# A change to a kernel

A Trainium2 kernel in Tile. Each change is traced through the code before it is run; then its result is given, and at the end why.

## The inputs

From the reference program:

~~~python
D_MODEL = 1024
BATCH = 1
SEQ = 512
DEPTH = 1
CHUNK = 64
Q_BLOCK = 128
D_A = D_MODEL // 2
N_A = 64
H_A = D_A // N_A
LORA_W = max(32, int(round(1.8 * D_A ** 0.5 / 32)) * 32)
LORA_A = max(32, int(round(1.8 * D_A ** 0.5 / 32)) * 32)
LORA_G = max(32, int(round(0.6 * D_A ** 0.8 / 32)) * 32)
LNX_EPS = 64e-5
D_B = D_MODEL // 2
HD_B = 64
H_B = D_B // HD_B
D_FF = ((8 * D_MODEL // 3 + 255) // 256) * 256
RMS_EPS = 1e-6
SHIFT_COLS = 3 * D_A + LORA_W + LORA_A + LORA_G
FOX_COLS = 3 * D_B + H_B
IN_COLS = SHIFT_COLS + FOX_COLS + 2 * D_MODEL
kernel_name = "rwkv7_fox_gated_macaron_block"
_drawn_inputs = setup_inputs
def setup_inputs(seed: int = 0) -> dict:
    key = jax.random.key(seed)
    ks = jax.random.split(key, 28)
    L = DEPTH
    f32 = jnp.float32
    def nrm(k, shape, scale):
        return jax.random.normal(k, shape, f32) * scale
    def gain(k, shape):
        return 1.0 + 0.05 * jax.random.normal(k, shape, f32)
    return {
        "x": nrm(ks[0], (BATCH, SEQ, D_MODEL), 1.0),
        "ffn1_norm": gain(ks[1], (L, D_MODEL)),
        "ffn1_w1": nrm(ks[2], (L, D_MODEL, D_FF), D_MODEL ** -0.5),
        "ffn1_w3": nrm(ks[3], (L, D_MODEL, D_FF), D_MODEL ** -0.5),
        "ffn1_w2": nrm(ks[4], (L, D_FF, D_MODEL), D_FF ** -0.5),
        "mix_norm": gain(ks[5], (L, D_MODEL)),
        "w_in": nrm(ks[6], (L, D_MODEL, IN_COLS), D_MODEL ** -0.5),
        "shift_mu": jax.random.uniform(ks[7], (L, SHIFT_COLS), f32),
        "rwkv_w0": jax.random.uniform(ks[8], (L, D_A), f32, -6.5, -1.5),
        "rwkv_w_up": nrm(ks[9], (L, LORA_W, D_A), 0.5 * LORA_W ** -0.5),
        "rwkv_a0": nrm(ks[10], (L, D_A), 0.1),
        "rwkv_a_up": nrm(ks[11], (L, LORA_A, D_A), LORA_A ** -0.5),
        "rwkv_g_up": nrm(ks[12], (L, LORA_G, D_A), LORA_G ** -0.5),
        "rwkv_k_k": 0.85 + 0.05 * jax.random.normal(ks[13], (L, D_A), f32),
        "rwkv_k_a": gain(ks[14], (L, D_A)),
        "rwkv_r_k": nrm(ks[15], (L, H_A, N_A), 0.1),
        "rwkv_lnx_g": gain(ks[16], (L, D_A)),
        "rwkv_lnx_b": nrm(ks[17], (L, D_A), 0.02),
        "rwkv_proj": nrm(ks[18], (L, D_A, D_MODEL), D_A ** -0.5),
        "fox_f_bias": 2.0 + 0.5 * jax.random.normal(ks[19], (L, H_B), f32),
        "fox_q_norm": gain(ks[20], (L, HD_B)),
        "fox_k_norm": gain(ks[21], (L, HD_B)),
        "fox_proj": nrm(ks[22], (L, D_B, D_MODEL), D_B ** -0.5),
        "w_out": nrm(ks[23], (L, D_MODEL, D_MODEL), D_MODEL ** -0.5),
        "ffn2_norm": gain(ks[24], (L, D_MODEL)),
        "ffn2_w1": nrm(ks[25], (L, D_MODEL, D_FF), D_MODEL ** -0.5),
        "ffn2_w3": nrm(ks[26], (L, D_MODEL, D_FF), D_MODEL ** -0.5),
        "ffn2_w2": nrm(ks[27], (L, D_FF, D_MODEL), D_FF ** -0.5),
        "final_norm": gain(jax.random.fold_in(key, 99), (D_MODEL,)),
    }
def setup_inputs(seed=0):
    import zlib
    import numpy as np
    out = dict(_drawn_inputs(seed))
    spreads = {}
    factors = {'rwkv_w_up': 8.0,
     'rwkv_a0': 5.371,
     'rwkv_k_k': 4.188,
     'rwkv_k_a': 3.855,
     'rwkv_lnx_g': 4.191,
     'rwkv_lnx_b': 8.0,
     'fox_q_norm': 7.86,
     'fox_k_norm': 8.0,
     'ffn2_norm': 3.047}
    for name, (base, spread) in spreads.items():
        noise = np.random.default_rng([zlib.crc32(name.encode()), seed]).standard_normal(out[name].shape)
        drawn = base * np.exp(spread * noise) if base else spread * noise
        out[name] = __import__('jax').numpy.asarray(drawn.astype(out[name].dtype))
    for name, factor in factors.items():
        out[name] = (out[name] * factor).astype(out[name].dtype)
    return out
~~~

## The kernel

This version passes the check below. Parts that the changes do not touch are left out, as marked.

~~~python
import math
from contextlib import ExitStack
import concourse.bass as bass
import concourse.tile as tile
from concourse import mybir
from concourse.masks import make_identity
from concourse._compat import with_exitstack
F32 = mybir.dt.float32
F32R = mybir.dt.float32r
BF16 = mybir.dt.bfloat16
AF = mybir.ActivationFunctionType
ALU = mybir.AluOpType
AX = mybir.AxisListType
PSUM = bass.MemoryType.PSUM
DRAM = bass.MemoryType.DRAM
P = 128
T = 512
D = 1024
KD = D // P
# ... lines 20 to 22 left out
NP = DA // P
C = 32
NC = T // C
# ... lines 26 to 50 left out
):
    nc = tc.nc
    dve, act, pool, pe = nc.vector, nc.scalar, nc.gpsimd, nc.tensor
    cp = ctx.enter_context(tc.tile_pool(name="cp", bufs=1))
    xp = ctx.enter_context(tc.tile_pool(name="xp", bufs=1))
    wp = ctx.enter_context(tc.tile_pool(name="wp", bufs=2))
    tp = ctx.enter_context(tc.tile_pool(name="tp", bufs=4))
    pm = ctx.enter_context(tc.tile_pool(name="pm", bufs=2, space=PSUM))
    pr = ctx.enter_context(tc.tile_pool(name="pr", bufs=3, space=PSUM))
    pf = ctx.enter_context(tc.tile_pool(name="pf", bufs=3, space=PSUM))
    dp = ctx.enter_context(tc.tile_pool(name="dp", bufs=1, space=DRAM))
# ... lines 62 to 64 left out
    def tmp(name, shape=(P, T), dt=F32, tag="t", **kw):
        return tp.tile(list(shape), dt, tag=tag, name=name, **kw)
    ident = cp.tile([P, P], F32, name="ident")
# ... lines 68 to 91 left out
    def load_raw(aps, kt, n, raw=None, keep=False):
        if raw is None:
            raw = wp.tile([P, kt, n], F32, tag="raw", name="raw", bufs=4)
# ... lines 95 to 100 left out
    def split_w(raw, kt, n, eng=None, own=None):
        if own is None:
            hi = wp.tile([P, kt, n], F32R, tag="whi", name="whi", bufs=2)
# ... lines 104 to 112 left out
        return split_w(load_raw(aps, kt, n, keep=keep), kt, n, eng, own)
    def mm3(ps, whi, wlo, xhi, xlo, first, last, keep=False):
# ... lines 115 to 124 left out
    def halved(src):
        hi, lo = tmp("shi", dt=F32R), tmp("slo", dt=F32R)
        marks["cast"] = act.copy(hi[:], src)
        dve.tensor_tensor(lo[:], src, hi[:].bitcast(F32), op=ALU.subtract)
        return hi, lo
    def summed(ps, mat, parts):
        for i, part in enumerate(parts):
# ... lines 132 to 146 left out
    class Norm:
# ... lines 148 to 151 left out
        def scale(s, c, eng=None):
# ... lines 153 to 162 left out
        def square(s, c, eng=None):
# ... lines 164 to 166 left out
            else:
                sq = tmp("sq")
# ... lines 169 to 180 left out
        def sums(s):
            s.ps = bank("ssum", pr)
            return summed(s.ps[:], onesr, s.parts)
        def root(s):
            ln = tmp("rln")
            ln_act(ln[:], s.ps[:], bias=epsr[:, 0:1], scale=1.0 / D)
            s.rstd = xp.tile([P, T], F32, tag="rstd", name="rstd")
            act.activation(s.rstd[:], ln[:], AF.Exp, scale=-0.5)
        def finish(s):
            s.gather()
            s.sums()
            s.root()
        def cols(s, ps, whi, wlo, m, holes=(), ks=range(KD)):
            mms = []
            for k in ks:
                with tc.issue_after(holes.pop(0).ins) if holes else ExitStack():
                    mms.append(mm3(ps, whi[:, k, 0:m], wlo[:, k, 0:m], s.hi[k][:], s.lo[k][:], k == 0, k == KD - 1))
# ... lines 198 to 207 left out
    gtp = bank("gtp", pr)
    pe.transpose(gtp[:, 0:8], g1, ident[0:8, 0:8])
    dve.tensor_copy(par[:, 0:8], gtp[:, 0:8])
    nrm = Norm(PAR_FFN1)
    with tc.tile_pool(name="x0", bufs=1) as x0:
        keep = tc.keep_in_program_order
# ... lines 214 to 225 left out
        def turn(c):
            xtps[c] = bank("xtp", pr)
            for b in range(NB):
                keep(pe.transpose(xtps[c][:, b * P:(b + 1) * P], xin[c // 2][:, b, (c % 2) * P:(c % 2 + 1) * P], ident[:]))
        def copy(c):
            keep(act.copy(xT[c][:], xtps[c][:]))
        def part(c, lo, eng=dve):
# ... lines 233 to 237 left out
            elif eng is act:
                keep(act.activation(hi[:], xT[c][:], AF.Copy, scale=g))
            else:
                keep(dve.tensor_scalar(hi[:], xT[c][:], g, None, op0=ALU.mult))
        def cut(i, lo):
# ... lines 243 to 245 left out
            return keep(act.copy(hi_[:], wraw[i][:]))
# ... lines 247 to 254 left out
        copy(0)
        cut(0, False)
        copy(1)
        part(0, False)
        part(0, True)
        cut(0, True)
        part(1, False, act)
# ... lines 262 to 266 left out
        part(1, True)
        for n in range(3):
            product(0, 1, n)
        copy(2)
        copy(3)
        part(2, False)
        part(2, True)
# ... lines 274 to 280 left out
        part(3, False, act)
        part(3, True)
        for n in range(3):
            product(0, 3, n)
        copy(4)
        copy(5)
        part(4, False)
        part(4, True)
# ... lines 289 to 293 left out
        part(5, False, act)
        part(5, True)
        for n in range(3):
            product(0, 5, n)
        copy(6)
        copy(7)
        part(6, False)
        part(6, True)
# ... lines 302 to 304 left out
        part(7, False, act)
        cut(2, True)
        part(7, True)
# ... lines 308 to 317 left out
        first.append([i.ins for i in (hi3, lo3, done)])
        with tc.issue_after(hi3.ins), tc.issue_after(lo3.ins):
# ... lines 320 to 322 left out
    tc.keep_in_program_order(pin)
# ... lines 324 to 331 left out
    def masks():
        pool.memset(gmask[:], 1.0)
        for b in range(4):
            for j, strict in ((0, ALU.is_gt), (1, ALU.is_ge)):
                v = gmask[b * 32:(b + 1) * 32, j, :]
                pool.affine_select(out=v, in_=v, compare_op=strict, fill=0.0, base=0,
                                   pattern=[[1, C]], channel_multiplier=-1)
# ... lines 339 to 364 left out
    def place_params():
        ptp = bank("ptp")
        pe.transpose(ptp[:, 0:PAR_N], rows, ident[0:PAR_N, 0:PAR_N])
# ... lines 368 to 376 left out
    class Seven:
        def __init__(s, nrm, w1, w3, hp, store, place, own, area, both, half, mid, out):
# ... lines 379 to 382 left out
            s.dh, s.dl = [half[:, i * T:(i + 1) * T] for i in range(2)]
# ... lines 384 to 387 left out
        def sums(s, n):
# ... lines 389 to 392 left out
            for k, c in ks:
                dve.tensor_tensor(e1[:, c], x[k][:, 0:H], x[k][:, H:T], op=ALU.subtract)
                act.activation(e3[:, c], x[k + 4][:, H:T], AF.Copy, scale=pc(g + k + 4))
                act.activation(e1[:, c], e1[:, c], AF.Copy, scale=pc(g + k))
# ... lines 397 to 400 left out
            for i, e in enumerate((e1, e2, e3, e4)):
                hi, lo = [s.hp.tile([P, T], F32R, name=f"e{i}{n}{t}", tag=tags[2 * i + j]) for j, t in enumerate("hl")]
                sign = -1.0 if i == 1 else 1.0
                if i == 1:
                    act.activation(hi[:], e, AF.Copy, scale=-1.0)
                else:
                    act.copy(hi[:], e)
                dve.scalar_tensor_tensor(lo[:], e, sign, f32(hi[:]), op0=ALU.mult, op1=ALU.subtract)
                s.E[i].append((hi, lo))
# ... lines 410 to 417 left out
        def cast(s, dst, src):
            keep(act.copy(dst, src))
# ... lines 420 to 424 left out
            return [wp.tile([P, KD, P], F32R, tag=t, name=t, bufs=2) for t in ("whi", "wlo")]
        def add(s, to, a, b):
            keep(dve.tensor_tensor(to, a, b, op=ALU.add))
        def run(s, j, kind, nxt):
# ... lines 429 to 462 left out
            else:
# ... lines 464 to 468 left out
                def c2():
                    new["p"].append(s.pair())
# ... lines 471 to 473 left out
            a_, sa, h = tmp("fa"), tmp("fs"), tmp("fh")
# ... lines 475 to 478 left out
            rstd = s.nrm.rstd
# ... lines 480 to 485 left out
            if kind == "S":
                mine = s.ready.pop(j)
# ... lines 488 to 506 left out
                ar = dv(a_[:], a_[:], rstd[:], ALU.mult)
# ... lines 508 to 535 left out
            else:
                tiles = s.ready.pop(j)["p"]
                pa, pb = bank("pa"), bank("pb", pr)
                def fa():
                    keep(dve.tensor_tensor(a_[:], pa[:], rstd[:], op=ALU.mult))
# ... lines 541 to 565 left out
        def last(s):
# ... lines 567 to 569 left out
    keep = tc.keep_in_program_order
    def ffn(nrm, w1, w3, w2, nxt, during=(), first=None, final=None, seven=None):
        with tc.tile_pool(name="hp", bufs=1) as hp:
            hh, hl, done = [], [], []
            def store(hi, lo):
                hh.append(hi)
                hl.append(lo)
            def place_h(j):
                got = []
                for i in "hl":
                    n = 2 * (j - 10) + (i == "l")
                    pool_, tag = (rtp, f"{seven['stream']}{n}") if 0 <= n < KD else (hp, f"h{i}{j}")
                    got.append(pool_.tile([P, T], F32R, name=f"h{i}{j}", tag=tag))
# ... lines 583 to 590 left out
            def evacuate():
                while done:
                    j, pa, pb = done.pop(0)
                    a = tmp("fa")
                    dve.tensor_tensor(a[:], pa[:], nrm.rstd[:], op=ALU.mult)
                    sa = tmp("fs")
                    gate_ = act.activation(sa[:], a[:], AF.Silu)
                    b = pb
                    if not seven:
                        b = tmp("fb")
                        dve.tensor_tensor(b[:], pb[:], nrm.rstd[:], op=ALU.mult)
                    h = tmp("fh")
# ... lines 603 to 610 left out
            for j in range(KF):
                c0 = j * P
                if sv and seven["from"] <= j < seven["to"]:
# ... lines 614 to 617 left out
                    if j == seven["to"] - 1:
                        sv.last()
# ... lines 620 to 625 left out
                else:
                    pa = bank("pa", pf if early else pm)
                    pb = bank("pb", pr)
                    gates = []
                    got = sv.ready.pop(j)["p"] if sv and j in sv.ready else (None, None)
                    for ps, w, ready in ((pa, w1, got[0]), (pb, w3, got[1])):
                        with ExitStack() as order:
                            for i in behind if early else ():
                                order.enter_context(tc.issue_after(i))
                            mms = nrm.cols(ps[:], *(ready or load_w([(0, w[0][:, c0:c0 + P])], KD, P)), P, gates)
                        if early and w is w1:
                            with tc.issue_after(mms[-1].ins):
                                total = nrm.sums()
# ... lines 639 to 641 left out
                if j == 0:
                    nrm.gather()
                    if not first:
                        nrm.sums()
                        nrm.root()
                if j in during:
                    with tc.issue_after(pin.ins):
                        during[j]()
                done.append((j, pa, pb))
                if nrm.rstd is not None:
                    evacuate()
                for n in range(2):
                    if sv and j == seven["sums"][n]:
                        with ExitStack() as order:
                            for i in sv.end if first else ():
                                order.enter_context(tc.issue_after(i.ins))
                            sv.sums(n)
                if sv and j == seven["sums"][1]:
# ... lines 660 to 663 left out
            for m in range(KD - (final is not None)):
# ... lines 665 to 670 left out
                if sv:
                    o = tmp("fo")
                    dve.tensor_tensor(o[:], ps[:], nrm.rstd[:], op=ALU.mult)
                dve.scalar_tensor_tensor(xT[m][:], o[:], 0.5, xT[m][:], op0=ALU.mult, op1=ALU.add)
                nxt(m)
            if final is not None:
                m = KD - 1
                quarters = [(k0, min(4, KF - k0)) for k0 in range(0, KF, 4)]
                ws = [load_w([(0, w2[0][k0 * P:(k0 + kn) * P, m * P:(m + 1) * P])], kn, P, own=i)
                      for i, (k0, kn) in enumerate(quarters)]
                for h in range(2):
# ... lines 682 to 688 left out
                    if sv:
                        o = tmp("fo")[:, 0:T // 2]
                        dve.tensor_tensor(o, ps[:, 0:T // 2], nrm.rstd[:, cols], op=ALU.mult)
                    dve.scalar_tensor_tensor(xT[m][:, cols], o, 0.5, xT[m][:, cols], op0=ALU.mult, op1=ALU.add)
                    final(h)
    mix = Norm(PAR_MIX)
    xsave = dp.tile([KD, P, T], F32, name="xsave")
    def mix_add(c):
        nc.gpsimd.dma_start(xsave[c], xT[c][:])
        mix.add(c)
    def early_places(hp):
        return (hp.tile([P, 4 * T], F32, name="wsum")[:], hp.tile([P, 4 * T], F32R, name="wtwo")[:],
                hp.tile([P, D], F32R, name="wone")[:], xp.tile([P, T], F32, name="mid", tag="acc", bufs=2)[:], tmp("gate")[:])
    ffn(nrm, ffn1_w1, ffn1_w3, ffn1_w2, mix_add, {2: load_params, 19: masks, 20: place_params}, first,
        seven={"fast": (5, 6, 8, 9, 11, 12, 14, 15, 17), "from": 4, "to": 18, "sums": (1, 2), "own": 4, "stream": "xT", "places": early_places, "after": None})
# ... lines 704 to 707 left out
    with ExitStack() as mx:
        rp = mx.enter_context(tc.tile_pool(name="rp", bufs=1))
        sctx = ExitStack()
        sp = sctx.enter_context(tc.tile_pool(name="sp", bufs=1))
        G = [[sp.tile([P, NC, 2, C], F32, name=f"G{p}{q}", tag=f"G{p}{q}") for q in range(2)] for p in range(NP)]
        BKs = [sp.tile([P, NC, 2, C], F32, name=f"BK{p}", tag=f"BK{p}") for p in range(NP)]
        def duo(tag, name, dt=F32):
            return sp.tile([P, 2, T], dt, name=name, tag=tag)
# ... lines 716 to 718 left out
        Tall = sp.tile([P, 2 * C * C], F32, name="Tall", tag="Tall")
# ... lines 720 to 727 left out
        def shifted(o, src, rows, mu):
            act.activation(o[0:rows, :], src[0:rows, :], AF.Copy, scale=omu[0:rows, mu - PAR_MU:mu - PAR_MU + 1])
            dve.scalar_tensor_tensor(o[0:rows, 1:T], src[0:rows, 0:T - 1], pc(mu)[0:rows, :], o[0:rows, 1:T],
                                     op0=ALU.mult, op1=ALU.add)
        mix.gather()
        psa, psg = bank("pl"), bank("pl")
        mms = mix.cols(psa[0:72, :], *load_w([(0, W[:, COL_W:COL_W + 64]), (64, W[:, COL_F:COL_F + 8])], KD, 72), 72)
        wg = load_w(win(COL_G, 96), KD, 96)
        with tc.issue_after(mms[-1].ins):
            mms = mix.cols(psg[0:96, :], *wg, 96, ks=range(2))
        with tc.issue_after(mms[-1].ins):
            total = mix.sums()
        with tc.issue_after(total.ins):
            mix.cols(psg[0:96, :], *wg, 96, ks=range(2, KD))
        mix.root()
        tc.keep_in_program_order(act.preload_act_table_set("sigmoid_and_others"))
        rc = rp.tile([P, NB], F32, name="rc")
        rps = bank("rct", pr)
        for b in range(NB):
            pe.transpose(rps[:, b * P:(b + 1) * P], mix.rstd[:, b * P:(b + 1) * P], ident[:])
        dve.tensor_copy(rc[:], rps[:, 0:T:P])
        la = rp.tile([P, T], F32, name="la", tag="la")
        lg = tmp("lg")
        lgsave = dp.tile([96, T], F32, name="lgsave")
        fz = la
        def normed(ps, rows=P):
            u = tmp("u")
            dve.tensor_tensor(u[0:rows, :], ps[0:rows, :], mix.rstd[0:rows, :], op=ALU.mult)
            return u
        u = normed(psa, 72)
        shifted(la, u, 64, PAR_MUA)
        dve.tensor_scalar(fz[64:72, :], u[64:72, :], pc(PAR_F)[64:72, :], None, op0=ALU.add)
        u = normed(psg, 96)
        shifted(lg, u, 96, PAR_MUG)
        act.activation(la[0:32, :], la[0:32, :], AF.Tanh)
# ... lines 763 to 765 left out
        act.copy(lw[q0], la[q0, :])
        act.copy(lw[q2], la[q0, :])
        dve.tensor_tensor(lw[q1], la[q0, :], f32(lw[q0]), op=ALU.subtract)
        act.copy(lx[q1], la[q1, :])
        act.copy(lx[q0], la[q1, :])
        dve.tensor_tensor(lx[q2], la[q1, :], f32(lx[q1]), op=ALU.subtract)
        zslots = [h for g in G[3] for h in (g[:, 0:8], g[:, 8:16])] + [BKs[3][:, 0:8], BKs[3][:, 8:16]]
        zslots = [h.rearrange("p c a t -> p (c a t)") for h in zslots] + spare[0:2]
        za = []
        for p in range(NP):
            za.append((zslots[2 * p], zslots[2 * p + 1]))
            for i, (w_, x_, par0, o) in enumerate(((uw, lw, PAR_W0, zslots[2 * p]), (ux, lx, PAR_A0, zslots[2 * p + 1]))):
                ps = bank("pz", (pr, pf)[i])
                pe.matmul(ps[:], w_[0:96, p * P:(p + 1) * P], x_[0:96, :], start=True, stop=True)
                tc.keep_in_program_order(act.activation(o, ps[:], AF.Sigmoid, bias=pc(par0 + p)))
        logs = tc.keep_in_program_order(act.preload_act_table_set("natural_log_exp_and_others"))
# ... lines 782 to 784 left out
        t2 = pctx.enter_context(tc.tile_pool(name="t2", bufs=1, side="right"))
        cmask = t2.tile([P, T], F32, name="cmask")
        pool.memset(cmask[:], 1.0)
        pool.memset(cmask[:].rearrange("p (c t) -> p c t", t=C)[:, :, 0:1], 0.0)
        Ld = dp.tile([P, C, C], F32, name="Ld")
        Td = dp.tile([P, C, C], F32, name="Td")
        V4 = rp.tile([P, NP, T], F32, name="V4", tag="V4")
        vs = [V4[:, p] for p in range(NP)]
        bsave = dp.tile([NP, P, T], F32, name="bsave")
        ch = lambda t: t[:].rearrange("p (c t) -> p c t", t=C)
        alt = {"Pi": Tall[:, 0:T], "kk": Tall[:, T:2 * T], "Pp": Tall[:, 2 * T:2 * T + NC * (C + 1)]}
        def prep(name, p, n=T):
            if p % 2 == 0:
                return alt[name]
            t = t2.tile([P, n], F32, name=name, tag=name)
            return t[:]
        def work(name, dt=F32):
            late = name in ("kka", "rk", "bon")
            return t2.tile([P, T], dt, name=name, tag="sb" if late else "sa", bufs=3 if late else 5)
        def column(c0, p, o, mu):
            ps = bank("pk")
            mms = mix.cols(ps[:], *load_w(win(c0 + p * P), KD, P), P)
            u = t2.tile([P, T], F32, name="u", tag="u", bufs=3)
            dve.tensor_tensor(u[:], ps[:], mix.rstd[:], op=ALU.mult)
            shifted(o, u, P, PAR_MU + mu + p)
            return mms
        gsave = dp.tile([2 * KD, P, T], F32, name="gsave")
        def plain_gate(m):
            ps = bank("pgt")
            mms = mix.cols(ps[:], *load_w(win(COL_GA + m * P), KD, P), P)
            g = xp.tile([P, T], F32, tag="acc", name="gs", bufs=2)
            if m < NP:
                dve.tensor_tensor(g[:], ps[:], mix.rstd[:], op=ALU.mult)
            else:
                act.copy(g[:], ps[:])
            nc.gpsimd.dma_start(gsave[m], g[:])
            return mms
        def step(p):
            if p % 3 == 0:
                k, r = spare[2], spare[3]
            else:
                k, r = [t2.tile([P, T], F32, name=f"{n}{p}")[:] for n in "kr"]
            v = vs[p]
            cz, a = za[p]
            BK = BKs[p]
            column(DA, p, k, 4)
            kk = prep("kk", p)
            act.activation(kk[:], k[:], AF.Copy, scale=pc(PAR_KK + p))
            sq = work("ksq")
            act.activation(sq[:], kk[:], AF.Square)
            hi, lo = work("khi", F32R), work("klo", F32R)
            split(hi[:], lo[:], sq[:])
            t = work("kt")
            act.activation(t[:], a[:], AF.Identity, bias=nka[:, p:p + 1], scale=pc(PAR_KA + p))
            dve.scalar_tensor_tensor(k[:], t[:], 1.0, k[:], op0=ALU.add, op1=ALU.mult)
            dve.tensor_tensor_scan(cz[:], cmask[:], cz[:], initial=0.0, op0=ALU.mult, op1=ALU.add)
            Pp = prep("Pp", p, NC * (C + 1)).rearrange("p (c t) -> p c t", t=C + 1)
            pool.memset(Pp[:, :, 0:1], 1.0)
            Pi = prep("Pi", p)
            with tc.issue_after(logs.ins):
                act.activation(Pi[:], cz[:], AF.Exp, scale=DEC)
                act.activation(Pp[:, :, 1:C + 1], ch(cz), AF.Exp, scale=-DEC)
            pool.tensor_copy(PC[:, p, :], Pp[:, :, C])
# ... lines 848 to 850 left out
            with tc.issue_after(mms[2].ins):
# ... lines 852 to 855 left out
            with tc.issue_after(logs.ins):
                act.activation(rn[:], rn[:], AF.Ln, bias=tiny[:, 0:1])
            act.activation(rn[:], rn[:], AF.Exp, scale=-0.5)
# ... lines 859 to 862 left out
            for q in range(2):
                s = slice(q * 64, (q + 1) * 64)
                dve.scalar_tensor_tensor(G[p][q][s, :, 0, :], ch(kk)[s], -1.0, Pp[s, :, 0:C],
                                         op0=ALU.mult, op1=ALU.mult)
            for q in range(2):
                s = slice(q * 64, (q + 1) * 64)
                dve.tensor_tensor(G[p][q][s, :, 1, :], ch(r)[s], Pp[s, :, 1:C + 1], op=ALU.mult)
            column(2 * DA, p, v, 8)
            mms = plain_gate(p)
            gps = [pr.tile([P, 8, 2, C], F32, tag="b", name="gp") for _ in range(2)]
            for a_ in range(2):
                with tc.issue_after(mms[5].ins):
# ... lines 875 to 881 left out
                for q in range(2):
                    g = (a_ + q) % 2
                    o = slice((1 - q) * 64, (2 - q) * 64)
                    dve.tensor_tensor(
                        G[p][q][o, g * 8:(g + 1) * 8].rearrange("p c a t -> p c (a t)"),
                        gps[g][o].rearrange("p c a t -> p c (a t)"),
                        gmask[o].rearrange("p a t -> p (a t)").unsqueeze(1).broadcast_to([64, 8, 2 * C]),
                        op=ALU.mult)
            for q in range(2):
                r0 = (1 - q) * 64
                un = (q * NP + p) * NC
                nc.gpsimd.dma_start(Ld[un:un + NC].rearrange("c s t -> s c t"), G[p][q][r0:r0 + C, :, 0, :])
                pool.memset(G[p][q][r0:r0 + C, :, 0, :], 0.0)
            rk = work("rk")
            dve.scalar_tensor_tensor(rk[:], r[:], pc(PAR_RK + p), k[:], op0=ALU.mult, op1=ALU.mult)
            ps = bank("pn", pr)
            hi, lo = work("rhi", F32R), work("rlo", F32R)
            split(hi[:], lo[:], rk[:])
            with tc.issue_after(gm.ins):
# ... lines 901 to 909 left out
        t2 = fctx.enter_context(tc.tile_pool(name="fx", bufs=1, side="right"))
        Lu = Ls[:].rearrange("p a b -> p (a b)").rearrange("p (s t) -> p s t", t=C)
        nc.gpsimd.dma_start(Lu, Ld[:])
        pool.memset(Tall[:], 0.0)
        TT = t2.tile([P, 2 * T], F32, tag="pt", name="TT")
        pool.memset(TT[:], 0.0)
        pool.memset(TT[:, 0:C * C:C + 1], 1.0)
        TT = TT[:].rearrange("p (a b) -> p a b", b=C)
        prod = t2.tile([P, C * C // 4], F32, name="prod", tag="tr", bufs=2)
        for t in range(C - 1):
            n, m = t + 1, C - 1 - t
            pv = prod[:, 0:n * m].rearrange("p (a b) -> p a b", b=m)
            dve.tensor_tensor(pv, TT[:, 0:n, t:t + 1].broadcast_to([P, n, m]),
                              Lu[:, t, n:C].unsqueeze(1).broadcast_to([P, n, m]), op=ALU.mult)
            inv = dve.tensor_tensor(TT[:, 0:n, n:C], TT[:, 0:n, n:C], pv, op=ALU.add)
        tw = nc.scalar.dma_start(Td[:], TT)
        Tb = Tall[:].rearrange("p (a c t) -> p a c t", a=2, c=NC)
        tv = Td[:].rearrange("(q i u) s t -> q i s u t", q=2, i=2)
        for i in range(2):
            for q in range(2):
                o = i * 64 + q * C
                (nc.scalar, nc.gpsimd)[q].dma_start(
                    Tb[o:o + C].rearrange("p a c t -> p (a c) t")[:, :, q * C:(q + 1) * C], tv[q, i])
        def heads():
            return [(p, q) for p in range(NP) for q in range(2)]
        def half(q):
            return slice(q * 64, (q + 1) * 64)
        def load_qk(p):
            both = []
            for c0, par0 in ((COL_Q, PAR_Q), (COL_KF, PAR_K)):
                o = t2.tile([P, T], F32, name=f"qk{c0}{p}", tag=f"qk{c0}{p}")
                ps = bank("pq")
                mix.cols(ps[:], *load_w(win(c0 + p * P), KD, P), P)
                act.copy(o[:], ps[:])
                both.append((o, par0))
            qks[p] = both
        def squares_of(p):
            parts = []
            for o, par0 in qks[p]:
                if p < NP // 2:
                    dve.tensor_tensor(o[:], o[:], mix.rstd[:], op=ALU.mult)
                sq = tmp("qsq")
                act.activation(sq[:], o[:], AF.Square)
                parts.append(halved(sq[:]))
            return parts
        def head_sum(p, n, part):
            ps = bank("pq2")
            for i in range(2):
                keep(pe.matmul(ps[:], bonesr[:], part[i][:], start=i == 0, stop=i == 1))
            o, par0 = qks[p][n]
            rn = tmp("qrn")
            act.activation(rn[:], ps[:], AF.Ln, bias=epsr[:, 0:1], scale=1.0 / 64)
            qks["last"] = act.activation(rn[:], rn[:], AF.Exp, scale=-0.5)
            dve.scalar_tensor_tensor(o[:], o[:], pc(par0), rn[:], op0=ALU.mult, op1=ALU.mult)
            qks[p][n] = o
        qks = {}
        vw = [load_w([(0, W[k0 * P:(k0 + 2) * P, COL_VF:COL_VF + 512])], 2, 512, dve) for k0 in range(0, KD, 2)]
        vt = []
        vps = [bank(f"pv{b}", q_) for b, q_ in zip(range(NB), (pm, pm, pf, pf))]
        for kg, (wh, wl) in enumerate(vw):
            for b in range(NB):
                bs = slice(b * P, (b + 1) * P)
                for k in range(2):
                    kk = kg * 2 + k
                    mm3(vps[b][:], mix.hi[kk][:, bs], mix.lo[kk][:, bs], wh[:, k, :], wl[:, k, :],
                        kk == 0, kk == KD - 1)
        for b in range(NB):
            o = vts[b]
            act.activation(o[:], vps[b][:], AF.Copy, scale=rc[:, b:b + 1])
            vt.append(o)
        plain_gate(NP)
        plain_gate(NP + 1)
# ... lines 982 to 1013 stand in the diff
            act.activation(nf[FR, :], fz[FR, :], AF.Abs)
            act.activation(nf[FR, :], nf[FR, :], AF.Exp, scale=-1.0)
            act.activation(nf[FR, :], nf[FR, :], AF.Ln, bias=onec[FR, 0:1])
            dve.scalar_tensor_tensor(nf[FR, :], fz[FR, :], 0.0, nf[FR, :], op0=ALU.min, op1=ALU.subtract)
            dve.tensor_tensor_scan(fz[FR, :], ones[FR, 0:1].broadcast_to([8, T]), nf[FR, :], initial=0.0, op0=ALU.mult, op1=ALU.subtract)
            for q in range(2):
                o = (1 - q) * 64
                pool.memset(f32(klc[q][:]), 0.0)
                dve.tensor_copy(klc[q][o:o + 8, :], fz[FR, :])
# ... lines 1023 to 1029 stand in the diff
        def operands(p):
            qp, kp = qks[p]
            qa = [t2.tile([P, T], F32R, tag=f"qa{q}", name=f"qa{q}") for q in range(2)]
            kb = [t2.tile([P, T], F32R, tag=f"kb{q}", name=f"kb{q}") for q in range(2)]
            for q in range(2):
                h_, g_ = half(q), half(1 - q)
                h = 2 * p + q
                act.copy(qa[q][h_, :], qp[h_, :])
                dve.tensor_tensor(qa[q][g_, :], qp[h_, :], f32(qa[q][h_, :]), op=ALU.subtract)
                dve.tensor_copy(kb[q][h_, :], kp[h_, :])
                dve.tensor_copy(kb[q][g_, :], kp[h_, :])
                dve.tensor_tensor(klc[q][h_, :], kp[h_, :], f32(kb[q][h_, :]), op=ALU.subtract)
                act.copy(qb[q][h_, :], qp[h_, :])
                dve.tensor_copy(qb[q][g_, :], sel[g_, h:h + 1].broadcast_to([64, T]))
            mx_ = [tp.tile([P, PAD], F32, tag=f"mx{q}", name=f"mx{q}", bufs=2) for q in range(2)]
            pairs[p] = qa, kb, mx_
        class Unit:
            def __init__(s, p, i):
                s.p, s.i, s.bl = p, i, ((0, 1), (2,), (3,))[i]
                s.at = {b: sum(c + 1 for c in s.bl[:j]) * P for j, b in enumerate(s.bl)}
                s.w = sum(b + 1 for b in s.bl) * P
            def logits(s):
                qa, kb, mx_ = pairs[s.p]
                s.lps = []
                for q in range(2):
                    lp = pf.tile([P, T], F32, tag="b", name="lp")
                    s.lps.append(lp)
                    for b in s.bl:
# ... lines 1058 to 1060 left out
                        keep(pe.matmul(l, qb[q][:, bs], klc[q][:, 0:n], start=False, stop=False))
# ... lines 1062 to 1075 left out
            def turned(s):
                s.trs = []
                for q in range(2):
                    tpp = s.lps[q]
                    for k in range(s.w // P):
                        keep(pe.transpose(tpp[:, k * P:(k + 1) * P], pts[:, q, k * P:(k + 1) * P], ident[:]))
                    tr = t2.tile([P, T], F32, tag="tr", name="tr", bufs=2)
                    act.copy(tr[:, 0:s.w], tpp[:, 0:s.w])
                    s.trs.append(tr)
            def values(s):
                av, qp = s.lps[1], qks[s.p][0]
                for j, b in enumerate(s.bl):
                    for k in range(b + 1):
                        o = s.at[b] + k * P
                        for q in range(2):
                            h = 2 * s.p + q
                            keep(pe.matmul(av[half(q), j * P:(j + 1) * P], vt[k][:, h * 64:(h + 1) * 64],
                                           s.trs[q][:, o:o + P], start=k == 0, stop=k == b))
                dve.tensor_copy(qp[:, s.bl[0] * P:(s.bl[-1] + 1) * P], av[:, 0:len(s.bl) * P])
                if s.i == 2:
                    yb.append(qp)
        units = [Unit(p, i) for p in range(NP) for i in range(3)]
        sums = [(0, n, part) for n, part in enumerate(first_parts)]
        tasks = [("qk", p, n) for p in (2, 3) for n in range(2)] + [("gate", n + NP + 3, 0) for n in range(9)]
        def task_w(t):
            c0 = (COL_Q, COL_KF)[t[2]] + t[1] * P if t[0] == "qk" else COL_GA + t[1] * P
            return load_w(win(c0), KD, P)
        def wide():
            w = task_w(tasks[0])
            for n, t in enumerate(tasks):
                nw = task_w(tasks[n + 1]) if n + 1 < len(tasks) else None
                ps = bank("pq" if t[0] == "qk" else "pgt")
                for k in range(KD):
                    mm3(ps[:], w[0][:, k, :], w[1][:, k, :], mix.hi[k][:], mix.lo[k][:], k == 0, k == KD - 1, True)
                    if k < KD - 1:
                        yield
                w = nw
                if t[0] == "qk":
                    o = t2.tile([P, T], F32, name=f"qk{t[2]}{t[1]}", tag=f"qk{(COL_Q, COL_KF)[t[2]]}{t[1]}")
                    dve.tensor_tensor(o[:], ps[:], mix.rstd[:], op=ALU.mult)
                    qks.setdefault(t[1], []).append((o, (PAR_Q, PAR_K)[t[2]]))
                    if t[2] == 1:
                        sums.extend((t[1], i, part) for i, part in enumerate(squares_of(t[1])))
                else:
                    g = xp.tile([P, T], F32, tag="acc", name="gs", bufs=2)
                    dve.tensor_tensor(g[:], ps[:], mix.rstd[:], op=ALU.mult)
                    with tc.issue_after(qks["last"].ins):
# ... lines 1123 to 1128 stand in the diff
            n = min(n, left[0])
            left[0] -= n
            for _ in range(n):
                next(products)
# ... lines 1133 to 1139 stand in the diff
            xps = pr.tile([P, 2, 64], F32, tag="b", name="xps")
            for p, q in heads():
                o = (p // 2) * 64 + q * C
                keep(pe.matmul(xps[o:o + C, p % 2, :], G[p][q][:, c, 0, :], R[:, p, q, :], start=True, stop=True,
                               tile_position=(0, o)))
            Xs = sp.tile([P, 2, 64], F32, tag="Xs", name="Xs", bufs=2)
# ... lines 1146 to 1158 stand in the diff
            some(n[0])
            if u:
                u.turned()
            else:
                head_sums()
            ups = pr.tile([P, 2, 64], F32, tag="b", name="ups")
            for p in range(NP):
                h = half(p // 2)
                keep(pe.matmul(ups[h, p % 2, :], Tb[h, p % 2, c, :], Xs[h, p % 2, :], start=True, stop=True))
            for i in range(2):
# ... lines 1169 to 1177 stand in the diff
            head_sums()
            if c + 1 < NC:
                sps = pr.tile([P, NP, 64], F32, tag="b", name="sps")
                for p, q in heads():
                    keep(pe.matmul(sps[half(q), p, :], Dt[:, p, q, :], R[:, p, q, :], start=True, stop=True))
                for q in range(2):
                    decay = dve.tensor_tensor(Rn[half(q), :, q, :], sps[half(q)],
                                              PC[half(q), :, c:c + 1].broadcast_to([64, NP, 64]), op=ALU.mult)
            yps = pr.tile([P, NP, C], F32, tag="b", name="yps")
            for p, q in heads():
                keep(pe.matmul(yps[half(q), p, :], R[:, p, q, :], G[p][q][:, c, 1, :], start=True, stop=True))
            act.copy(V4[:, :, cs], yps[:])
            if u:
                u.values()
            if c + 1 < NC:
# ... lines 1193 to 1199 stand in the diff
        def proj(w, y):
            wh, wl = w
            ps = bank("ppj")
            for k in range(NP):
                for n, (a, b) in enumerate(((wh, 0), (wh, 1), (wl, 0))):
                    keep(pe.matmul(ps[:], a[:, k, :], y[k][b], start=k == 0 and n == 0, stop=k == NP - 1 and n == 2))
            return ps
        def halves(tiles):
            return [t[:, i * 8:(i + 1) * 8].rearrange("p c a t -> p (c a t)") for t in tiles for i in range(2)]
        with tc.issue_after(qks["tanh"].ins):
            logs = act.preload_act_table_set("natural_log_exp_and_others")
        gslot = halves([g for gg in G for g in gg])
        tslot = [Tall[:, i * T:(i + 1) * T] for i in range(4)]
        ya = [duo(f"BK{p}", f"ya{p}", F32R) for p in range(NP)]
        ya = [[t[:, i] for i in range(2)] for t in ya]
        gup = gslot[10]
        nc.sync.dma_start(gup[0:96, :], rwkv_g_up[0])
        lg = gslot[11]
        nc.sync.dma_start(lg[0:96, :], lgsave[:])
        bons = gslot[12:16]
        for p in range(NP):
            nc.sync.dma_start(bons[p], bsave[p])
        parts = [[t2.tile([P, T], F32R, tag=f"{n}{q}", name=f"y{n}{q}")[:] for q in range(2)] for n in ("qa", "kb", "klc")]
        parts.append([rp.tile([P, T], F32R, tag="la", name="yla")[:], t2.tile([P, T], F32R, tag="qb1", name="yqb")[:]])
        for p in range(NP):
            split(*parts[p], vs[p])
        ybs = []
        for p in range(NP):
            o = vtp.tile([P, T], F32R, name=f"yh{p}", tag=f"vt{p}")
            l = t2.tile([P, T], F32R, name=f"yl{p}", tag=f"qk{COL_KF}{p}")
            split(o[:], l[:], yb[p][:])
            ybs.append((o[:], l[:]))
        def fox(m):
            g = gslot[m]
            nc.gpsimd.dma_start(g, gsave[KD + m])
            ps = proj(proj_w(m, fox_proj), ybs)
            dve.scalar_tensor_tensor(g, g, 1.0, ps[:], op0=ALU.add, op1=ALU.mult)
        ycs, sums, roots = [], [], []
        def centred(p, pool_):
            yc = bank("yc", pool_)
            for i in range(2):
                keep(pe.matmul(yc[:], center[:], parts[p][i], start=i == 0, stop=i == 1))
            ycs.append(yc)
        def squared(p):
            sq = gslot[8 + p % 2]
            act.activation(sq, ycs[p][:], AF.Square)
            sums.append(halved(sq))
        def summing(p):
            ps = bank("pg", pf)
            for i in range(2):
                keep(pe.matmul(ps[:], bonesr[:], sums[p][i][:], start=i == 0, stop=i == 1))
            rn = tslot[p]
            with tc.issue_after(logs.ins):
                act.activation(rn, ps[:], AF.Ln, bias=epsl[:, 0:1], scale=1.0 / 64)
                act.activation(rn, rn, AF.Exp, scale=-0.5)
        def normed_y(p):
            y = vs[p]
# ... lines 1257 to 1263 left out
        for p in range(NP):
            centred(p, pr if p < 3 else pf)
# ... lines 1266 to 1278 left out
        def ahead_of(m):
            with tc.issue_after(squares.ins):
                rw.append(proj_w(m, rwkv_proj, own=m))
# ... lines 1282 to 1287 left out
        parted = normed_y(3)
# ... lines 1289 to 1294 left out
        slot = [h[:, i] for h in [duo(f"RD{p}", f"ga{p}") for p in range(NP)] for i in range(2)]
        for m in range(KD):
            nc.gpsimd.dma_start(slot[m], gsave[m])
            if NP <= m < NP + 3:
                dve.tensor_tensor(slot[m], slot[m], mix.rstd[:], op=ALU.mult)
        def late_tanh(m, behind):
            if m < NP + 3:
                with tc.issue_after(behind.ins):
                    act.activation(slot[m], slot[m], AF.Tanh, scale=0.5)
        for m in range(3):
            late_tanh(m, parted)
# ... lines 1306 to 1310 left out
        ml = [sp.tile([P, NP, T], F32R, name="ml0", tag="Tall"), rp.tile([P, NP, T], F32R, name="ml1", tag="V4")]
        ml = [t[:, p] for t in ml for p in range(NP)]
        mh = [h[:, i] for h in [duo(f"G{p}{q}", f"mh{p}{q}", F32R) for p in (2, 3) for q in range(2)] for i in range(2)]
        for m in range(KD):
# ... lines 1315 to 1318 left out
            ms.append((mh[m], ml[m]))
# ... lines 1320 to 1334 left out
    def after():
        fin["fg"] = fp.tile([P, D], F32, name="fg", tag="fg")
        nc.gpsimd.dma_start(fin["fg"][:], final_norm.unsqueeze(0).broadcast_to([P, D]))
# ... lines 1338 to 1341 left out
    def tokens(m, b0, nb):
        ps = pr.tile([P, nb, P], F32, tag="b", name="ot")
        for b in range(nb):
            pe.transpose(ps[:, b, :], xT[m][:, (b0 + b) * P:(b0 + b + 1) * P], ident[:])
        ms_ = slice(m * P, (m + 1) * P)
        dve.tensor_tensor(fin["O"][m // 4][:, b0:b0 + nb, m % 4 * P:(m % 4 + 1) * P], ps[:], fin["fg"][:, ms_].unsqueeze(1).broadcast_to([P, nb, P]), op=ALU.mult)
    def almost(m):
        if m == 0:
            tc.keep_in_program_order(act.preload_act_table_set("natural_log_exp_and_others"))
            act.activation(fin["acc"][:], xT[m][:], AF.Square)
        else:
            sq = tmp("osq")
            act.activation(sq[:], xT[m][:], AF.Square)
            pool.tensor_tensor(fin["acc"][:], fin["acc"][:], sq[:], op=ALU.add)
        tokens(m, 0, NB)
    def final(h):
        m, b0 = KD - 1, 2 * h
        hs = slice(b0 * P, (b0 + 2) * P)
        act.activation(fin["sq7"][:, hs], xT[m][:, hs], AF.Square)
# ... lines 1361 to 1366 left out
        act.activation(r, ps[:, b0:b0 + 2], AF.Ln, bias=epsr[:, 0:1], scale=1.0 / D)
        act.activation(r, r, AF.Exp, scale=-0.5)
        for b, c, e in ((b0, 0, dve), (b0 + 1, 1, act), (b0, 1, dve), (b0 + 1, 0, dve)):
            o = fin["O"][c][:, b]
            if e is act:
                act.activation(o, o, AF.Copy, scale=fin["fr"][:, b:b + 1])
# ... lines 1373 to 1375 left out
    ffn(nrm2, ffn2_w1, ffn2_w3, ffn2_w2, almost, final=final,
        seven={"fast": (2, 3, 5, 6, 8, 9, 11, 12, 14, 15, 17, 18), "from": 1, "to": 19, "sums": (0, 0), "own": 5, "stream": "xS", "places": places, "after": after})
# ... lines 1378 to 1381 left out
def kernel(**inputs):
# ... lines 1383 to 1387 left out
    for name in _INS:
        a = np.ascontiguousarray(inputs[name])
        arrays[f"in_{name}_dram"] = a
        args.append(nc.dram_tensor(f"in_{name}_dram", a.shape, mybir.dt.from_np(a.dtype), kind="ExternalInput").ap())
# ... lines 1392 to 1396 left out
~~~

## The check

Each version is built for the chip and then run in the instruction-level simulator with its race detector on. The run must end, and the outputs must be finite and agree with the reference within bounds. A version can fail by a data race, a semaphore race, a deadlock, NaN or inf, wrong values, a read of memory that it has not written, or a refusal by the build. The simulator fills memory that was never written with NaN and refuses most reads of bytes that still belong to an earlier tile. Tile gives a tile its slot at its first write; tiles of one tag take their slots in the order in which the code first writes them, while other ready work may be reordered; a deadlock over slots is found when the kernel is built.

## Change 1, to the kernel above

~~~diff
--- before.py
+++ after.py
@@ -982,32 +982,7 @@
         load_qk(0)
         load_qk(1)
         ahead = plain_gate(NP + 2)[-1]
-        with tc.issue_after(inv.ins):
-            first_parts = squares_of(0)
-        RD = [sp.tile([P, 2, NP, 2, 64], F32, name=f"RD{i}", tag=f"RD{i}") for i in range(4)]
-        Rs, Ds = [RD[i // 2][:, i % 2] for i in range(4)], [RD[2 + i // 2][:, i % 2] for i in range(4)]
-        for q in range(2):
-            pool.memset(Rs[0][half(q), :, q, :], 0.0)
-            for i in range(4):
-                o = (1 - q) * 64
-                pool.memset(Rs[i][o:o + 32, :, q, :], 0.0)
-                pool.tensor_copy(Ds[i][half(q), :, q, :],
-                                 ident[half(q), half(q)].unsqueeze(1).broadcast_to([64, NP, 64]))
-        keep = tc.keep_in_program_order
-        def stage(c):
-            vp = pr.tile([P, NP, 2, 64], F32, tag="b", name="vp")
-            for p in range(NP):
-                keep(pe.transpose(vp[0:64, p].rearrange("p a b -> p (a b)"), vs[p][:, c * C:(c + 2) * C], ident[:]))
-            bp = pr.tile([P, NP, 2, 64], F32, tag="b", name="bp")
-            for p in range(NP):
-                keep(pe.transpose(bp[:, p].rearrange("p a b -> p (a b)"),
-                                  BKs[p][:, c:c + 2].rearrange("p c a b -> p (c a b)"), ident[:]))
-            for j in range(2):
-                Rj, Dj = Rs[(c + j) % 4], Ds[(c + j) % 4]
-                for q in range(2):
-                    o = 32 + (1 - q) * 64
-                    act.copy(Rj[o:o + 32, :, q, :], vp[j * C:(j + 1) * C, :, q, :])
-                    act.copy(Dj[half(1 - q), :, q, :], bp[half(j), :, q, :])
+        klc = [t2.tile([P, T], F32R, name=f"klc{q}", tag=f"klc{q}") for q in range(2)]
         def forget():
             FR = slice(64, 72)
             nf = tmp("nf", (72, T))
@@ -1023,7 +998,33 @@
             for q in range(2):
                 o = (1 - q) * 64
                 dve.tensor_tensor(klc[q][o + 32:o + 40, :], fz[FR, :], f32(klc[0][FR, :]), op=ALU.subtract)
-        klc = [t2.tile([P, T], F32R, name=f"klc{q}", tag=f"klc{q}") for q in range(2)]
+        with tc.issue_after(inv.ins):
+            first_parts = squares_of(0)
+            forget()
+        RD = [sp.tile([P, 2, NP, 2, 64], F32, name=f"RD{i}", tag=f"RD{i}") for i in range(4)]
+        Rs, Ds = [RD[i // 2][:, i % 2] for i in range(4)], [RD[2 + i // 2][:, i % 2] for i in range(4)]
+        for q in range(2):
+            pool.memset(Rs[0][half(q), :, q, :], 0.0)
+            for i in range(4):
+                o = (1 - q) * 64
+                pool.memset(Rs[i][o:o + 32, :, q, :], 0.0)
+                pool.tensor_copy(Ds[i][half(q), :, q, :],
+                                 ident[half(q), half(q)].unsqueeze(1).broadcast_to([64, NP, 64]))
+        keep = tc.keep_in_program_order
+        def stage(c, keep=keep):
+            vp = pr.tile([P, NP, 2, 64], F32, tag="b", name="vp")
+            for p in range(NP):
+                keep(pe.transpose(vp[0:64, p].rearrange("p a b -> p (a b)"), vs[p][:, c * C:(c + 2) * C], ident[:]))
+            bp = pr.tile([P, NP, 2, 64], F32, tag="b", name="bp")
+            for p in range(NP):
+                keep(pe.transpose(bp[:, p].rearrange("p a b -> p (a b)"),
+                                  BKs[p][:, c:c + 2].rearrange("p c a b -> p (c a b)"), ident[:]))
+            for j in range(2):
+                Rj, Dj = Rs[(c + j) % 4], Ds[(c + j) % 4]
+                for q in range(2):
+                    o = 32 + (1 - q) * 64
+                    act.copy(Rj[o:o + 32, :, q, :], vp[j * C:(j + 1) * C, :, q, :])
+                    act.copy(Dj[half(1 - q), :, q, :], bp[half(j), :, q, :])
         pts = t2.tile([P, 2, T], F32, tag="pt", name="pts")
         qb = [rp.tile([P, T], F32R, name="qb0", tag="la"), t2.tile([P, T], F32R, name="qb1", tag="qb1")]
         yb, pairs = [], {}
@@ -1123,6 +1124,7 @@
                         qks["tanh"] = act.activation(g[:], g[:], AF.Tanh, scale=0.5)
                     nc.sync.dma_start(gsave[t[1]], g[:])
                 yield
+        stage(0, lambda i: i)
         products = wide()
         left = [KD * len(tasks)]
         def some(n):
@@ -1133,7 +1135,6 @@
         def head_sums():
             if sums:
                 head_sum(*sums.pop(0))
-        stage(0)
         some_of = [(3, 1, 3)] * 16
         def read(c):
             R = Rs[c % 4]
@@ -1146,13 +1147,16 @@
             dve.tensor_copy(Xs[:], xps[:])
             return Xs
         def unit(n):
-            return units[n] if 0 <= n < len(units) else None
+            return units[n // 4 * 3 + n % 4] if n >= 0 and n % 4 < 3 else None
         with tc.issue_after(ahead.ins):
+            head_sums()
+            head_sums()
+            operands(0)
             Xs = read(0)
         for c in range(NC):
             R, Rn, Dt = Rs[c % 4], Rs[(c + 1) % 4], Ds[c % 4]
             cs = slice(c * C, (c + 1) * C)
-            u, v = unit(c - 2), unit(c - 1)
+            u, v = unit(c - 1), unit(c)
             n = some_of[c]
             if c % 2 == 0 and c + 2 < NC:
                 stage(c + 2)
@@ -1169,9 +1173,9 @@
                 act.copy(R[64:96, 2 * i:2 * i + 2, 0, :], ups[64 * i:64 * i + 32])
                 act.copy(R[0:32, 2 * i:2 * i + 2, 1, :], ups[64 * i + 32:64 * i + 64])
             some(n[1])
+            if c % 4 == 3 and c // 4 + 1 < NP:
+                operands(c // 4 + 1)
             if v:
-                if v.i == 0:
-                    operands(v.p)
                 v.logits()
                 v.weights()
             some(n[2])
@@ -1193,7 +1197,6 @@
                 Xs = read(c + 1)
             if c == 0:
                 with tc.issue_after(decay.ins):
-                    forget()
                     sums.extend((1, i, part) for i, part in enumerate(squares_of(1)))
         def proj_w(m, wt, own=None):
             return load_w([(0, wt[0][:, m * P:(m + 1) * P])], NP, P, own=own, keep=wt is rwkv_proj or m > 3)
~~~

### Trace

1. The hunks, in order.
   - Hunk 1 moves `klc` (t2, tags `klc0`/`klc1`) and the definition of `forget` earlier.
   - Hunk 2 calls `forget()` right after `squares_of(0)` under `issue_after(inv.ins)`. It re-places the `RD` memsets, and `stage` gains a `keep` parameter.
   - Hunks 3 and 4 call `stage(0, lambda i: i)` before `wide()`, without kept order on its eight transposes (pr tag `b`).
   - Hunk 5 remaps `unit(n)` to four steps per pair, with the fourth step empty. It puts two `head_sums()` and `operands(0)` before the loop, and makes `u, v = unit(c-1), unit(c)`.
   - Hunk 6 calls `operands(c // 4 + 1)` at c = 3, 7, 11.
   - Hunk 7 drops `forget()` from c = 0. `squares_of(1)` stays there.

2. Are names bound and bytes written before the moved `forget`? `fz` is `la`, whose rows 64:72 are written by `dve.tensor_scalar(fz[64:72, :], ...)` long before. `klc[q]` is fully cleared by `pool.memset(f32(klc[q][:]), 0.0)`, then rows 64:72 and 96:104 (q=0) or 0:8 and 32:40 (q=1) are filled. `operands` then writes the other half of each. `qb0` takes tag `la` after `fz`; its first write is in `operands(0)`, after `forget` in the code. Closed.

3. Is `stage(0)` without kept order harmful? Its transposes go to separate 128-column parts of `vp` and `bp`, and nothing accumulates in either bank. The ACT copies depend on the transposes through their tiles. The default `keep=keep` is evaluated after `keep` is assigned. Closed.

4. The unit mapping. c=0: v=unit(0) is units[0] and u is None. c=3: u=units[2], v=None. c=4: u=None, v=units[3]. c=15: u=unit(14)=units[11], v=None. All twelve units get both halves. `v.logits` follows `u.turned`, whose copies free `u.lps[0]`, so the three pf slots serve as in the old pairing. Closed.

5. When is each `head_sum` made? The list starts with (0,0) and (0,1), both popped before the loop. At c=0 `u` is None, so both `head_sums()` calls run on an empty list; at the end of c=0 `sums.extend` adds (1,0) and (1,1). At c=1 `u` is units[0], so `u.turned()` replaces the first call, and only the late call runs: (1,0). At c=2 again only the late call runs: (1,1). `operands(1)` at c=3 follows both. Data order is right there.

6. The tag `t` of `tp` has `bufs=4`. Do the first parts fit? `squares_of(0)` writes sq, hi, lo, sq, hi, lo. When the second lo is due, hi0, lo0, the second sq and hi1 fill four slots. That lo therefore waits for the matmuls of `head_sum(0, 0)`, which free hi0 and lo0. After it come `nf` and the first `qrn`. The second sq is freed by the second lo, so `nf` and `qrn` get slots. The head_sum matmuls do not need `nf`. No cycle before the loop.

7. Where does `squares_of(2)` fall? Each `some_of` entry is (3, 1, 3), seven products a step, and each task takes KD=8 of them. Products 1–7 are c=0 and 8–14 are c=1. In c=2, `some(n[0])` makes 15, 16 and 17. Number 16 ends task 1, ("qk", 2, 1), and calls `squares_of(2)`. At that point (1,1) is still in `sums`, so its hi and lo are still held. In the old schedule c=1 had `u` None and popped both (1,0) and (1,1), so nothing was held here.

8. Following tag `t` from there, in the order of first writes: sq2a, hi2a, lo2a, sq2b, hi2b, lo2b, then `qrn` of (1,1) from the late `head_sums()` of c=2, then `qrn` of (2,0).
   - Held at the start: hi and lo of (1,1). sq2a and hi2a bring the count to four.
   - lo2a waits for the matmuls of (1,1), which release two slots. These matmuls need no `t` slot, so this step proceeds.
   - After lo2a, sq2a is free; hi2a, lo2a, sq2b and hi2b fill all four.
   - lo2b, which reads sq2b and hi2b, needs a fifth. Only hi2a or lo2a can be freed, by the matmuls of `head_sum(2, 0)`, the late call of c=3.
   - `qrn` of (1,1) comes after lo2b in the tag, so it too waits for the matmuls of (2,0).

9. Can the matmuls of (2,0) run without that `qrn`? They write `bank("pq2")`. The definition of `bank` is left out. The paired forms `bank("pa")` and `bank("pa", pf if early else pm)` point to pm as its default, a pool with `bufs=2`. First writes in pm:
   - product 17 (c=2) opens task 2's bank, slot A;
   - (1,1)'s `pq2` at the end of c=2 takes slot B;
   - products 22–24 (`some(n[0])` of c=3) end task 2, and `dve.tensor_tensor(o[:], ps[:], mix.rstd[:], ...)` frees A;
   - product 25 (`some(n[1])` of c=3) opens task 3's bank in A;
   - (2,0)'s `pq2` at the end of c=3 needs A or B.

10. Does A come free in time? Task 3 ends with product 32, in `some(n[1])` of c=4. Its products use `mm3(..., True)`, and the `head_sum` matmuls are wrapped in `keep`, so products 29–32 are kept behind the matmuls of (2,0). A cannot be freed first.
    Does B come free? B is released when `act.activation(rn[:], ps[:], AF.Ln, ...)` of (1,1) has read it. That instruction's output is the `qrn` tile, which waits behind lo2b for a `t` slot.

11. The loop closes: matmuls of (2,0) → slot B → Ln of (1,1) → `qrn` slot → lo2b → release of hi2a/lo2a → matmuls of (2,0). Every edge is a slot or data edge in fixed order, and slot A is shut off by the kept order of the matmuls (step 10). Reordering other ready work cannot break it, since first writes of one tag keep code order and products 29–32 are kept behind the matmuls of (2,0).

12. The remaining pairs. (2,1) is popped early in c=4 because `u` is None, before product 32 calls `squares_of(3)`. (3,0) and (3,1) follow at c=4 and c=5, before `operands(3)` at c=11. No second fault there.

13. Weighing. Data order, rows of `klc`, and the unit mapping hold. The fault is the slot cycle between tag `t` and the pm banks at c=2 to c=3, made by popping only one sum at c=1. It rests on pm being the default of `bank`, which the printed calls support. It is met on every schedule, and a slot deadlock is found at build, before values or races could be seen. The forecast is a deadlock.

Verdict before the run: it deadlocks (chance of passing: 7 in 100).

### Result

The version deadlocked.

~~~text
DeadlockException: Deadlock detected!
Tile ga0_7060 (needed by I-7064, InstDMACopy from kernel.py::1300) is waiting for a slot of tag 'RD0' of pool 'sp' (bufs=1); all of that tag's slots are held by RD0_4848.
Tile ga2_7062 (needed by I-7068, InstDMACopy from kernel.py::1300) is waiting for a slot of tag 'RD2' of pool 'sp' (bufs=1); all of that tag's slots are held by RD2_4850.
Tile ga1_7061 (needed by I-7066, InstDMACopy from kernel.py::1300) is waiting for a slot of tag 'RD1' of pool 'sp' (bufs=1); all of that tag's slots are held by RD1_4849.
Tile ga3_7063 (needed by I-7072, InstDMACopy from kernel.py::1300) is waiting for a slot of tag 'RD3' of pool 'sp' (bufs=1); all of that tag's slots are held by RD3_4851.
Tile slo_5217 (needed by I-5219, InstTensorTensor from kernel.py::128) is waiting for a slot of tag 't' of pool 'tp' (bufs=4); all of that tag's slots are held by qsq_5214, shi_5210, shi_5216, slo_5211.
Tile whi_5532 (needed by I-5534, InstTensorCopy from kernel.py::109) is waiting for a slot of tag 'whi' (without tag= or offset=, a tile's tag is its name) of pool 'wp' (bufs=2); all of that tag's slots are held by whi_5222, whi_5357.
Tile raw_6051 (needed by I-6052, InstDMACopy from kernel.py::96) is waiting for a slot of tag 'raw' (without tag= or offset=, a tile's tag is its name) of pool 'wp' (bufs=4); all of that tag's slots are held by raw_5530, raw_5639, raw_5773, raw_5947.
Tile pq2_5394 (needed by I-5395, InstMatmult from kernel.py::958) is waiting for a slot of tag 'b' of pool 'pm' (bufs=2); all of that tag's slots are held by pq2_5277, pq_5361.
If the tiles on a line above must be live at the same time, raise bufs= for their tag or give some of them another tag.
  line 1396, in kernel: with tile.TileContext(nc, schedule_with_timeline_sim=True) as tc:
~~~

## Trying a fix

Step 11 found this fault: `slo_5217` is its lo2b, `qsq_5214`, `shi_5210`, `shi_5216` and `slo_5211` fill tag `t`, and `pq2_5394`, for (2,0), waits behind `pq2_5277`, for (1,1), and `pq_5361`. A repair must pop both pair-1 sums at c=1, before `squares_of(2)`.

~~~diff
--- before.py
+++ after.py
@@ -1164,5 +1164,5 @@
             if u:
                 u.turned()
-            else:
+            if not u or c == 1:
                 head_sums()
             ups = pr.tile([P, 2, 64], F32, tag="b", name="ups")
~~~

At c=1 the early call pops (1,0) and the late one (1,1), so product 16 finds `sums` empty. Then (2,0), (2,1), (3,0) and (3,1) fall at c=2 to c=5, as in the passing kernel. The new call follows the transposes of `u.turned()`, which need only work of c=0. No buffer is added. The remaining risk is a fault after c=3 hidden by the deadlock, such as the last unit ending at c=15; a pass is likely. Chance of passing: 84 in 100.

The patched version passed the check.

The run confirms that popping both pair-1 sums at c=1 cures the deadlock with the rest of the change kept; the patched version was not run on a chip. It gives up no part of the change. "A repair must pop both pair-1 sums at c=1" is too strong: a pop at the end of c=0, after `sums.extend`, also precedes product 16. That place was not run.

## Why change 1 failed

The rule stands in the section on the check: tiles of one tag are first written in the order in which the code writes them. A `qrn` that comes after a blocked lo in tag `t` must therefore wait too, and the bank that its Ln reads stays held. Before the change, `u` was None at c = 1 as well, and both sums of pair 1 were popped there.

On a chip. The build stops while the instructions are being ordered, so no program exists and nothing reaches a chip.

The trace in hindsight. Steps 7 to 11 decided it, and they hold: product 16 falls in c = 2 while (1,1) is still pending. Step 9 rested on the left-out definition of `bank`; the message settles that `pq` and `pq2` share tag `b` of `pm` with two slots. Step 12 found no second fault in the later pairs, and the patched version passed with the later sums at c = 2 to c = 5, so with the sums popped there the rest of the change has no fault that the check finds. The patched version pops (2,0) and (2,1) one step earlier than change 1 does, so its run does not test the places that change 1 gave them.

To carry over. When a schedule change moves a consumer behind a later producer of the same rotating tag, recount that tag in the order of its first writes, with producer calls inside generators included, and follow the consumer's own output tile and PSUM bank for a ring of slot waits.
